# A change to a kernel

A Trainium2 kernel in raw Bass. Each change is traced through the code before it is run; then its result is given, and at the end why.

## The inputs

From the reference program:

~~~python
D_MODEL = 1024
BATCH = 1
SEQ = 512
DEPTH = 1
HEAD_DIM = 64
NORM_EPS = 1e-6
RWKV_HEADS = 8
RWKV_WIDTH = RWKV_HEADS * HEAD_DIM
LORA_DECAY = 64
LORA_AAA = 64
LORA_GATE = 128
RWKV_COLS = 3 * RWKV_WIDTH + LORA_DECAY + LORA_AAA + LORA_GATE
RWKV_SPLITS = (RWKV_WIDTH, 2 * RWKV_WIDTH, 3 * RWKV_WIDTH,
               3 * RWKV_WIDTH + LORA_DECAY, 3 * RWKV_WIDTH + LORA_DECAY + LORA_AAA)
RWKV_GN_EPS = 64e-5
CONV_WIDTH = 512
CONV_K = 3
CONV_COLS = 3 * CONV_WIDTH
ATTN_GROUPS = ((128, 1), (512, 4), (2048, 16))
HEADS_PER_GROUP = 4
ATTN_HEADS = HEADS_PER_GROUP * len(ATTN_GROUPS)
ATTN_WIDTH = ATTN_HEADS * HEAD_DIM
ATTN_COLS = 3 * ATTN_WIDTH
ATTN_OUT_WIDTH = HEADS_PER_GROUP * HEAD_DIM
ALIBI_MAX_EXP = 8.0
N_BRANCH = 3
GATE_COLS = N_BRANCH * D_MODEL
IN_COLS = RWKV_COLS + CONV_COLS + ATTN_COLS + GATE_COLS
IN_SPLITS = (RWKV_COLS, RWKV_COLS + CONV_COLS, RWKV_COLS + CONV_COLS + ATTN_COLS)
D_FF = ((8 * D_MODEL + 767) // 768) * 256
~~~

The reference program's inputs, by name, type and shape:

~~~text
x: float32 [1, 512, 1024]
norm_mix_pre: float32 [1, 1024]
norm_mix_post: float32 [1, 1024]
norm_ffn_pre: float32 [1, 1024]
norm_ffn_post: float32 [1, 1024]
w_in: float32 [1, 1024, 8704]
rwkv_mu: float32 [1, 1792]
rwkv_w0: float32 [1, 512]
rwkv_w_up: float32 [1, 64, 512]
rwkv_a0: float32 [1, 512]
rwkv_a_up: float32 [1, 64, 512]
rwkv_g_up: float32 [1, 128, 512]
rwkv_k_k: float32 [1, 512]
rwkv_k_a: float32 [1, 512]
rwkv_r_k: float32 [1, 8, 64]
rwkv_ln_w: float32 [1, 512]
rwkv_ln_b: float32 [1, 512]
conv_w: float32 [1, 3, 512]
w_branch: float32 [1, 1280, 1024]
w_out: float32 [1, 1024, 1024]
w_ffn_in: float32 [1, 1024, 5632]
w_ffn_out: float32 [1, 2816, 1024]
~~~

## The kernel

This version passes the check below. Parts that the changes do not touch are left out, as marked.

~~~python
import math
from contextlib import ExitStack
import concourse.bass as bass
from concourse import mybir
def hybrid_layer(nc, x, norm_mix_post, norm_ffn_pre, norm_ffn_post, w_in, rwkv_w_up, rwkv_a_up, rwkv_g_up,
                 rwkv_ln_w, rwkv_ln_b, w_branch, w_out, w_ffn_in, w_ffn_out, x_t, channel_params, out, spill):
    F = mybir.dt.float32
    R = mybir.dt.float32r
    I32 = mybir.dt.int32
    ALU = mybir.AluOpType
    ACT = mybir.ActivationFunctionType
    AX = mybir.AxisListType.X
    P = 128
    SEQ, D = x.shape[1], x.shape[2]
    NT = SEQ // P
    KT = D // P
    HD = 64
    RW = rwkv_ln_w.shape[1]
    NH = RW // HD
    NJ = RW // P
    CW = 512
    CJ = CW // P
    HG, NG, NK = 4, 3, 2
# ... lines 24 to 32 left out
    CONV_T = 0
# ... lines 34 to 40 left out
    PITCH = SEQ + PAD
    LEVELS = 6
    SC = 256
    SLOT = KT * SC
# ... lines 45 to 47 left out
    LO_PARTS = 4
    S_REST = N_RWKV + NT * PER_T
    N_LEFT = N_WIN - S_REST
    N_MERGE, N_OUT, N_FIN, N_FOUT = D // SC, KT // 2, FT, FT // 2
    S_ATT = N_WIN + 1
# ... lines 53 to 59 stand in the diff
    C_MU = 0
    C_W0 = C_MU + RT
    C_A0 = C_W0 + NJ
# ... lines 63 to 66 left out
    C_PRE = C_CONV + 3 * CJ
    C_FPRE = C_PRE + KT
    N_PARAMS = C_FPRE + KT
    N_UNSCALED = 5
# ... lines 71 to 75 left out
    with ExitStack() as ctx:
# ... lines 77 to 83 left out
        w_raw = fixed("w_raw", [P, 2, SLOT])
        w_hi = fixed("w_hi", [P, 2, SLOT], R)
        w_lo = fixed("w_lo", [P, 2, SLOT], R)
        AT_A = top[0]
        a_hi = fixed("a_hi", [P, KT, SEQ], R)
        a_lo = fixed("a_lo", [P, KT, SEQ], R)
# ... lines 90 to 105 left out
        def arena(name, shape, offset, dt=F):
            assert ARENA + offset + size(shape) <= nc.sbuf_usable_end, (name, offset)
            return nc.alloc_sbuf_tensor_at(name, shape, dt, offset=ARENA + offset), offset + size(shape)
# ... lines 109 to 113 left out
        AT_Q = up32(ATT_T * PITCH * 4)
        y_c, AT_TAIL = arena("y_c", [P, 2, SEQ], AT_YC)
        causal, _ = arena("causal", [P, 2, P], AT_Q)
        wide_mask, _ = arena("wide_mask", [P, LEVELS, HD], AT_Q + 4 * 2 * P)
# ... lines 118 to 127 left out
        bias_win, _ = arena("bias_win", [P, HG, 2 * P], AT_YC)
# ... lines 129 to 137 left out
        skip_f, _ = arena("skip_f", [P, P], AT_ROWS + 4 * 2 * NJ * P)
        weights, _ = arena("weights", [P, NK, SEQ], AT_TAIL)
# ... lines 140 to 145 left out
        yb_lo, _ = arena("yb_lo", [P, CJ, PITCH], CONV_T * PITCH4, R)
# ... lines 147 to 160 left out
        wt, _ = arena("wt", [P, NH, HD], o)
        cum, o = arena("cum", [P, NJ, P], e)
        tt, _ = arena("tt", [P, NH, HD], e)
# ... lines 164 to 166 left out
        qb, _ = arena("qb", [P, NH, HD // 2], o)
        sq, o = arena("sq", [P, NJ, P], e)
        xs, _ = arena("xs", [P, NH, HD], e)
# ... lines 170 to 180 left out
        y_a, _ = arena("y_a", [P, NJ, SEQ], (o + 512 + 511) // 512 * 512)
# ... lines 182 to 196 left out
        BLK, HALF = KT // 2 * P, SEQ // 2
# ... lines 198 to 205 left out
        AT_FORM = lambda i: 4 * FT * SEQ + i * 4 * KT * HALF
        x1, _ = arena("x1", [P, NT, D], o)
        squares, row_at = arena("squares", [P, D], AT_FORM(S3))
        row, _ = arena("row", [P, D], row_at)
        gain_ffn, _ = arena("gain_ffn", [P, D], AT_FORM(A22))
        f_hi, f_lo = [], []
        for i in range(2):
            t, o = arena(f"f_hi_{i}", [P, 2, SEQ], AT_FORM(i), R)
            f_hi.append(t)
            t, o = arena(f"f_lo_{i}", [P, 2, SEQ], o, R)
            f_lo.append(t)
        a_norm, _ = arena("a_norm", [P, KT, SEQ], 4 * SEQ * 6)
        s_raw, _ = arena("s_raw", [P, 4, KT // 2, HALF], 4 * SEQ * 14)
        f_gate = nc.alloc_sbuf_tensor_at("f_gate", [P, SEQ], F, offset=AT_RUN)
        f_sig = nc.alloc_sbuf_tensor_at("f_sig", [P, SEQ], F, offset=AT_RUN + 4 * SEQ)
        def turned_over(name, shape, offset, dt=F):
            assert offset + size(shape) <= 2 * 4 * KT * SEQ
            return nc.alloc_sbuf_tensor_at(name, shape, dt, offset=AT_A + offset), offset + size(shape)
        late_hi, o = turned_over("late_hi", [P, 2, 3 * BLK], 0, R)
        late_lo, o = turned_over("late_lo", [P, 2, 3 * BLK], o, R)
        t4_raw, o = turned_over("t4_raw", [P, BLK], o)
        gate_1, o = turned_over("gate_1", [P, HALF], o)
# ... lines 228 to 233 stand in the diff
        t12_second, _ = arena("t12_second", [P, 2 * BLK], 4 * SEQ * 16)
        x1_wide, o = arena("x1_wide", [P, NT, D], 0)
        z_gained, o = arena("z_gained", [P, 2, D], o)
        ps = ctx.enter_context(nc.psum_tensor("ps", [P, 8, SEQ], F))
# ... lines 238 to 242 left out
        def sem(name):
            return ctx.enter_context(nc.semaphore(name))
        raw_loaded = [sem("raw_loaded_even"), sem("raw_loaded_odd")]
        hi_ready, lo_ready, slot_used = sem("hi_ready"), sem("lo_ready"), sem("slot_used")
        piece_loaded = [sem(f"piece_loaded_{i}") for i in range(len(PIECES))]
        second_loaded = [sem(f"second_loaded_{i}") for i in range(len(PIECES) - 1)] + [raw_loaded[1]]
# ... lines 249 to 294 left out
        y_std, y_ready, y_turned, y_a_ready = Signal("y_std"), Signal("y_ready"), Signal("y_turned"), Signal("y_a_ready")
# ... lines 296 to 304 left out
        class Later:
            def __init__(self, earlier, used):
                self.sem, self.base = earlier, used
# ... lines 308 to 313 stand in the diff
        form_hi_ready = after_turns(gate_ready)
        form_lo_made = after_turns(z_done)
        b_hi_made = after_turns(g_done)
        b_lo_made = after_turns(z_ready)
        t1_made = after_turns(sig_ready)
        t2_made = after_turns(sums_run)
        t3_made = after_turns(exps_ready)
        t4_made = after_turns(kk_ready)
        t12_hi_made = after_turns(sq_ready)
        t12_lo_made = after_turns(ssq_done)
        t4_hi_made = after_turns(ssq_ready)
        t4_lo_made = after_turns(norm_ready)
# ... lines 326 to 331 stand in the diff
        u2_done = after_turns(pairs_ready)
        c12_done = after_turns(halves_ready)
        u3_done = after_turns(cross_done)
        c21_done = after_turns(cross_ready)
        p1_kept = after_turns(w_done)
        q5_kept = after_turns(w_ready)
        y_less = after_turns(y_mid)
        sig1_ready = after_turns(y_sq)
        sig2_ready = after_turns(y_var)
        gate1_made = after_turns(y_std)
        f1_made = after_turns(y_turned)
        gate2_made = after_turns(u_done)
        up2_made = after_turns(s_done)
        SPILLED = [16 * sum(1 for n in range(N_RWKV, N_WIN) if (n - N_RWKV) % 2 == b) for b in range(2)]
        block = ctx.enter_context(nc.Block())
        def cols(j0, n=1, lo=PAD, width=SEQ):
            return proj[:, j0:j0 + n, lo:lo + width]
# ... lines 349 to 352 left out
            return ap.rearrange("p (i r) -> p r i", r=STRIDE)
        def unsort(ap):
            return ap.rearrange("p (r i) -> p i r", r=STRIDE)
# ... lines 356 to 362 stand in the diff
        FOUR_TILES = [(i + NH // 2 * a, half) for i in range(NH // 2) for half in range(2) for a in range(2)]
        lands = lambda h, half: half if h < NH // 2 else 1 - half
        LANDED = [(0, slice(0, NH // 2), slice(0, P), slice(0, P))] + [
# ... lines 366 to 407 left out
        a_block = {A11: a_norm[:, K1, EARLY], A12: a_norm[:, K2, EARLY], A22: a_norm[:, K2, LATE]}
# ... lines 409 to 411 left out
        mix_buf = lambda s: (S_FOUT + s) % 2
        x_bank = lambda s: (4, 1, 5)[s % 3]
        y_mix_bank = lambda s: 6 + s % 2
        z_mix_bank = lambda s: 2 + s % 2
# ... lines 416 to 421 stand in the diff
        row_ones = chunk_run[:, 0:P]
        z_of = lambda t: ps[:, 2 * t:2 * t + 2].rearrange("p a b -> p (a b)")
        def turn_bank(t, half):
# ... lines 425 to 427 left out
        class Chain:
            def __init__(self, eng, s):
                self.eng, self.sem, self.base, self.k, self.per, self.turn = eng, s, 0, 0, 0, 0
            def link(self, ins):
                self.k += 1
                ins.then_inc(self.sem, 1)
                self.eng.wait_ge(self.sem, self.turn * self.per + self.base + self.k)
# ... lines 435 to 442 left out
        def _(sp):
# ... lines 444 to 447 left out
            wd = w_ffn_out[0].rearrange("(n k p) c -> n p k c", p=P, k=2)
            def load(n, parts):
                b = par(n)
                if not (isinstance(n, int) and n < 2):
                    sp.wait_ge(lo_ready, lo_of(n - 2))
                for dst, src in parts:
                    sp.dma_start(dst, src).then_inc(raw_loaded[b], 16)
            def par(n):
                return par.b
            half8 = lambda b: w_raw[:, b].rearrange("p (k c) -> p k c", k=KT)
            half2 = lambda b: w_raw[:, b].rearrange("p (k c) -> p k c", k=2)
# ... lines 459 to 519 left out
            for m in range(N_OUT):
                par.b = (S_OUT + m) % 2
                load(S_OUT + m, [(half2(par.b), wo[m])])
                if m == 0:
                    sp.wait_ge(slot_used, S_ATT + 1)
                    sp.dma_start(x_in[:], x[0].rearrange("(t p) d -> p t d", p=P)).then_inc(xin_loaded, 16)
                    sp.dma_start(gain_mix[:], norm_mix_post.broadcast_to((P, D))).then_inc(gains_loaded, 16)
                if m == 1:
                    sp.wait_ge(slot_used, S_OUT)
                    sp.wait_ge(pair_merged, N_MERGE)
                    sp.dma_start(gain_pre[:], norm_ffn_pre.broadcast_to((P, D))).then_inc(gains_loaded, 16)
            wf2 = w_ffn_in[0].rearrange("(k p) (half n c) -> n half p k c", p=P, c=P, half=2)
# ... lines 532 to 538 stand in the diff
                if s == 0:
                    sp.wait_ge(late_lo_first.sem, late_lo_first.base + 1)
                else:
# ... lines 542 to 548 stand in the diff
                for half in range(2):
                    sp.dma_start(dst[:, half], wf2[N_PLAIN + s, half]).then_inc(mix_loaded[s % 2].sem, 16)
            for m in range(N_FOUT):
# ... lines 552 to 558 stand in the diff
            sp.wait_ge(out_stored, 16 * NT)
        def raw_value(n, i=None, stride=2):
            extra = sum(1 for m in range(S_FIN, min(n + 1, S_FOUT)) if m % 2 == n % 2)
            value = 16 * (n // 2 + n % 2 + extra)
            if i is None:
                return value
            return i * (stride // 2 * (32 if n >= S_FIN else 16)) + value
        @block.gpsimd
        def _(pool):
# ... lines 568 to 570 left out
            def low(n, b):
                pool.wait_ge(hi_ready, n + 1)
                for q in range(LO_PARTS):
                    c = slice(q * SLOT // LO_PARTS, (q + 1) * SLOT // LO_PARTS)
                    g.tensor_tensor(w_lo[:, b, c], w_raw[:, b, c], w_hi[:, b, c].bitcast(F), ALU.subtract).then_inc(lo_ready, 1)
            for i, (k0, k1) in enumerate(PIECES):
# ... lines 577 to 579 left out
                else:
                    pool.wait_ge(hi_ready, 1)
                g.tensor_tensor(w_lo[:, 0, c], w_raw[:, 0, c], w_hi[:, 0, c].bitcast(F),
                                ALU.subtract).then_inc(piece_lo_ready if k1 < KT else lo_ready, 1 if k1 < KT else LO_PARTS)
# ... lines 584 to 603 left out
            pool.wait_ge(lo_ready, lo_of(1))
# ... lines 605 to 636 left out
            pool.wait_ge(y_a_ready.sem, NT)
# ... lines 638 to 648 left out
            with pool.Fori(S_REST // 2 + 1, (S_FIN + 1) // 2, 1) as i:
                for b in range(2):
                    low(i * 2 + b, b)
            def b_low(s):
                b = mix_buf(s)
                pool.wait_ge(b_hi_made.sem, b_hi_made.base + s + 1)
                g.tensor_tensor(w_lo[:, b, 0:2 * BLK], w_raw[:, b, 0:2 * BLK], w_hi[:, b, 0:2 * BLK].bitcast(F),
                                ALU.subtract).then_inc(b_lo_made.sem, 1)
            def t12_low(s):
                b = mix_buf(s)
                pool.wait_ge(t12_hi_made.sem, t12_hi_made.base + s + 1)
                g.tensor_tensor(w_lo[:, b, 2 * BLK:], t12_of(s)[:], w_hi[:, b, 2 * BLK:].bitcast(F),
                                ALU.subtract).then_inc(t12_lo_made.sem, 1)
            def late_low(s):
                pool.wait_ge(late_neg_made.sem, late_neg_made.base + s)
# ... lines 664 to 673 stand in the diff
            t12_low(1)
            late_low(1)
            for n in range(N_MIX - 2):
# ... lines 677 to 679 left out
            low(S_FOUT, S_FOUT % 2)
            with pool.Fori((S_FOUT + 1) // 2, N_SLOTS // 2, 1) as i:
                for b in range(2):
                    low(i * 2 + b, b)
        @block.scalar
        def _(act):
# ... lines 686 to 688 left out
            def high(n, loaded, b):
                act.wait_ge(raw_loaded[b], loaded)
                if not (isinstance(n, int) and n < 2):
                    act.wait_ge(slot_used, n - 1)
                s.copy(w_hi[:, b], w_raw[:, b]).then_inc(hi_ready, 1)
            def root_mean_square(src, junk, c, root, squared, n, done):
                s.activation(junk, src, ACT.Square, accum_out=stat[:, c:c + 1]).then_inc(squared, 1)
                act.wait_ge(squared, n)
                s.activation(stat[:, root:root + 1], stat[:, c:c + 1], ACT.Sqrt, bias=stat[:, S_EPS:S_EPS + 1],
                             scale=1.0 / D).then_inc(done, 1)
            def z_root_of(t, turn, slots):
                if t < NT - 1:
                    act.wait_ge(z_tile_done, turn * (NT - 1) + t + 1)
                else:
                    act.wait_ge(slot_used, slots)
# ... lines 704 to 707 left out
            def high_turned(t):
                for half in range(2):
                    act.wait_ge(turned, 2 * t + half + 1)
                    s.copy(a_hi[:, 4 * half:4 * half + 4, t * P:(t + 1) * P], turned_half(t, half)).then_inc(h_hi_ready, 1)
# ... lines 712 to 714 left out
            for i, (k0, k1) in enumerate(PIECES):
                act.wait_ge(piece_loaded[i], 32)
                c = slice(k0 * SC, k1 * SC)
                s.copy(w_hi[:, 0, c], w_raw[:, 0, c]).then_inc(piece_hi_ready if k1 < KT else hi_ready, 1)
                for k in range(k0, k1):
                    s.activation(b_hi[:, k], x_ct[:, k], ACT.Copy,
                                 scale=params[:, C_PRE + k:C_PRE + k + 1]).then_inc(b_hi_ready, 1)
                act.wait_ge(second_loaded[i], 16)
                s.copy(w_hi[:, 1, c], w_raw[:, 1, c]).then_inc(second_hi_ready if k1 < KT else hi_ready, 1)
# ... lines 724 to 730 left out
            s.activation(rstd_x[:], ps[:, 6], ACT.Sqrt, bias=stat[:, S_EPS:S_EPS + 1], scale=1.0 / D).then_inc(root_x_ready, 1)
            high(3, raw_value(3), 1)
            for i in range(NT):
# ... lines 734 to 736 left out
                s.copy(a_hi[:, 2 * i:2 * i + 2], x_ct[:, 2 * i:2 * i + 2]).then_inc(a_hi_ready, 1)
# ... lines 738 to 740 left out
            def rwkv(T):
# ... lines 742 to 746 left out
                def evacuate(q):
# ... lines 748 to 753 left out
                    else:
                        act.wait_ge(slot_used, T * PER_T + (N_RWKV + k + 1))
# ... lines 756 to 759 left out
                    else:
                        s.copy(spill_buf[:, b, half], ps[:, 6 + half]).then_inc(spill_copied, 1)
# ... lines 762 to 790 left out
                s.activation(cum[:], cum[:], ACT.Exp, scale=DECAY).then_inc(exps_ready.sem, 1)
# ... lines 792 to 838 left out
                dst = y_a[:].rearrange("p j (t c) -> p j t c", c=P)[:, :, T]
# ... lines 840 to 843 left out
                last.then_inc(y_a_ready.sem, 1)
# ... lines 845 to 851 left out
            def keep(i):
# ... lines 853 to 857 left out
                else:
                    act.wait_ge(slot_used, n + 1)
                s.copy(spill_buf[:, b, half], ps[:, LEFT_BANK[i]]).then_inc(spill_copied, 1)
# ... lines 861 to 874 left out
            def turned_copy(u):
# ... lines 876 to 879 left out
                s.copy(pt_buf[:, u % 2, 0:n], ps[:, 4:6].rearrange("p a b -> p (a b)")[:, 0:n]).then_inc(probs_t_ready, 1)
            act.wait_ge(conv_step, 5)
            act.wait_ge(y_a_ready.sem, NT)
            for t in range(2 * NJ):
                s.copy(y_hi(t), y_part(t)).then_inc(y_hi_ready, 1)
# ... lines 885 to 921 left out
            for t in range(2 * NJ, BT):
                act.wait_ge(y_c_ready, t - 2 * NJ + 1)
                s.copy(y_hi(t), y_part(t)).then_inc(y_hi_ready, 1)
# ... lines 925 to 929 left out
            for g in range(N_MERGE):
# ... lines 931 to 934 left out
                s.copy(a_hi[:, 2 * g:2 * g + 2], merged[:, 2 * g:2 * g + 2]).then_inc(merged_ready, 1)
# ... lines 936 to 939 left out
            z_root_of(0, 0, S_FIN)
            z_root_of(1, 0, S_FIN)
            high_turned(0)
            high(S_FIN, raw_value(S_FIN), S_FIN % 2)
            high_turned(1)
            z_root_of(2, 0, S_FIN)
            z_root_of(3, 0, S_FIN)
            high_turned(2)
            high(S_FIN + 1, raw_value(S_FIN + 1), (S_FIN + 1) % 2)
            high_turned(3)
            for t in range(NT):
                x1_root_of(t)
            def plain_sigmoid(n):
                act.wait_ge(f_gate_ready, n + 1)
# ... lines 954 to 959 stand in the diff
                else:
                    act.wait_ge(s_made.sem, s_made.base + (S1, S2, S3, RS).index(f) + 1)
                s.copy(form_hi[f][:], form_raw(f)).then_inc(form_hi_ready.sem, 1)
            def b_high(m):
                b = mix_buf(m)
                act.wait_ge(mix_loaded[m % 2].sem, mix_loaded[m % 2].base + 32 * (m // 2 + 1))
                if m < 2:
                    act.wait_ge(slot_used, S_FOUT + m - 1)
                else:
                    act.wait_ge(c11_done.sem, c11_done.base + m - 1)
                s.copy(w_hi[:, b, 0:2 * BLK], w_raw[:, b, 0:2 * BLK]).then_inc(b_hi_made.sem, 1)
            def t12_high(m):
# ... lines 972 to 974 left out
                if m == 1:
                    act.wait_ge(slot_used, S_FOUT)
                s.copy(w_hi[:, mix_buf(m), 2 * BLK:], t12_of(m)[:]).then_inc(t12_hi_made.sem, 1)
# ... lines 978 to 997 stand in the diff
                    act.wait_ge(f_read, N_PLAIN - 1)
                else:
                    act.wait_ge(gate1_made.sem, gate1_made.base + m - 1)
                s.copy(c11_ps(m), x_ps(m)).then_inc(p1_kept.sem, 1)
            def keep_q5(m):
                act.wait_ge(q5_done.sem, q5_done.base + m + 1)
                if m < 2:
                    act.wait_ge(slot_used, S_FOUT)
                else:
                    act.wait_ge(up2_made.sem, up2_made.base + m - 1)
                s.copy(q5_sb[:, m % 2], y_ps(m)).then_inc(q5_kept.sem, 1)
# ... lines 1009 to 1013 left out
            def sigmoid_2(m):
                act.wait_ge(c21_done.sem, c21_done.base + m + 1)
                if m > 0:
                    act.wait_ge(f_act_ready, N_PLAIN + m)
                s.activation(gate_2[:], x_ps(m), ACT.Sigmoid).then_inc(sig2_ready.sem, 1)
            def f_high(m):
                act.wait_ge(f_act_ready, 2 * m + 2)
                if m >= 2:
                    act.wait_ge(slot_used, S_FOUT + m - 1)
                else:
                    freed = (p1_done, q5_done)[m]
                    act.wait_ge(freed.sem, freed.base + N_MIX)
                s.copy(f_hi[m % 2][:], f_all[:, 2 * m:2 * m + 2]).then_inc(f_hi_ready, 1)
# ... lines 1027 to 1059 stand in the diff
                if n == 0:
                    keep_p1(1)
                if n + 2 < N_MIX:
                    b_high(n + 2)
                if 0 < n < N_MIX - 1:
                    keep_p1(n + 1)
                if n + 2 < N_MIX:
                    t12_high(n + 2)
                else:
# ... lines 1069 to 1076 stand in the diff
                else:
                    f_high(n + 2 - N_MIX)
            sigmoid_2(N_MIX - 1)
            for m in range(2, N_FOUT):
                high(S_FOUT + m, raw_value(S_FOUT + m), (S_FOUT + m) % 2)
# ... lines 1082 to 1089 left out
        def _(dve):
# ... lines 1091 to 1093 left out
            def add_normed(t, xin, gain, dst, done):
# ... lines 1095 to 1098 left out
                v.tensor_tensor(dst[:, t], xin[:, t], row[:], ALU.add).then_inc(done, 1)
# ... lines 1100 to 1104 left out
            for k in range(KT):
# ... lines 1106 to 1108 left out
                for i, (k0, k1) in enumerate(PIECES):
                    if k == k1 - 1:
# ... lines 1111 to 1113 left out
                        else:
                            dve.wait_ge(hi_ready, 2)
                            dve.wait_ge(lo_ready, lo_of(0))
                        v.tensor_tensor(w_lo[:, 1, c], w_raw[:, 1, c], w_hi[:, 1, c].bitcast(F),
                                        ALU.subtract).then_inc(second_lo_ready if k1 < KT else lo_ready, 1 if k1 < KT else LO_PARTS)
            link(v.memset(proj[:, 0:RT, 0:PAD], 0.0))
            for k in range(1, KT):
# ... lines 1121 to 1123 left out
                v.tensor_tensor(sq_sum[:], sq_sum[:], sq_x[:, k % 2], ALU.add).then_inc(sq_added, 1)
# ... lines 1125 to 1127 left out
            def unscaled_out(n):
                dve.wait_ge(slot_used, n + 1)
                bank = 2 * (n % 3)
                v.tensor_tensor(cols(2 * n, 2), ps[:, bank:bank + 2], rstd_x[:].unsqueeze(1).broadcast_to((P, 2, SEQ)),
                                ALU.mult).then_inc(proj_out, 1)
            def low_part(i):
                dve.wait_ge(a_hi_ready, i + 1)
                k = slice(2 * i, 2 * i + 2)
                v.tensor_tensor(a_lo[:, k], x_ct[:, k], a_hi[:, k].bitcast(F), ALU.subtract).then_inc(a_lo_ready, 1)
# ... lines 1137 to 1193 left out
            for n in range(2, N_RWKV):
                if n < N_UNSCALED:
                    unscaled_out(n)
                else:
                    dve.wait_ge(slot_used, n + 1)
# ... lines 1199 to 1237 left out
            def rwkv(T):
# ... lines 1239 to 1242 left out
                def par(c, n=NJ):
                    return over(params[:, c:c + n], (P, n, P))
                need(xm_ready)
                v.tensor_tensor(kk[:], k_, par(C_KK), ALU.mult).then_inc(kk_ready.sem, 1)
# ... lines 1247 to 1284 left out
                v.tensor_tensor(rk[:], rk[:], par(C_RK), ALU.mult).then_inc(rk_ready.sem, 1)
# ... lines 1286 to 1305 left out
                v.tensor_tensor(first(0), first(0), qb[:].rearrange("p h (n b) -> p (h n) b", b=1),
                                ALU.add).then_inc(pairs_ready.sem, 1)
# ... lines 1308 to 1315 left out
                for lv in range(1, LEVELS - 1):
# ... lines 1317 to 1325 left out
                    for a, hs, to, landed in LANDED:
                        dst = first_half[lv](tt[to, hs]).rearrange("p h n b -> p (h n) b")
# ... lines 1328 to 1369 left out
                v.tensor_scalar(small[:, 48:48 + NH], small[:, 48:48 + NH], 1.0 / HD, GN_EPS, ALU.mult, ALU.add).then_inc(y_var.sem, 1)
# ... lines 1371 to 1386 left out
            def keep_values(t0, bank):
                for t in range(t0, t0 + 2):
                    dve.wait_ge(v_turned, t + 1)
                    v.tensor_copy(cols(ATT_T + 2 * AJ + t)[:, 0], ps[:, bank + t - t0]).then_inc(v_ready, 1)
# ... lines 1391 to 1423 left out
            def low_parts(t0, t1):
                for t in range(t0, t1):
                    dve.wait_ge(y_hi_ready, t + 1)
                    v.tensor_tensor(y_lo(t), y_part(t), y_hi(t).bitcast(F), ALU.subtract).then_inc(y_lo_ready, 1)
# ... lines 1428 to 1456 left out
            for j in range(2):
# ... lines 1458 to 1461 left out
                v.tensor_tensor(y_c[:, j], y_c[:, j], term, ALU.add).then_inc(y_c_ready, 1)
            dve.wait_ge(y_c_ready, 2)
            low_parts(2 * NJ, BT)
            for k in range(KT):
# ... lines 1466 to 1468 left out
                else:
                    dve.wait_ge(slot_used, S_ATT + 1)
                v.tensor_tensor(merged[:, k], ps[:, k % 4], g_att[:, k], ALU.mult).then_inc(att_merged, 1)
            dve.wait_ge(att_merged, KT)
            for g in range(N_MERGE):
                dve.wait_ge(slot_used, S_MERGE[g] + 1)
# ... lines 1475 to 1485 left out
                v.tensor_tensor(a_lo[:, 2 * g:2 * g + 2], pair, a_hi[:, 2 * g:2 * g + 2].bitcast(F), ALU.subtract).then_inc(a_lo_ready, 1)
# ... lines 1487 to 1499 left out
            def widened(t):
                dve.wait_ge(z_root, t + 1)
                for half in range(2):
                    c = slice(half * SEQ, (half + 1) * SEQ)
                    v.scalar_tensor_tensor(out=x1_wide[:, t, c], in0=x_gained[:, t, c], scalar=sigma(t), in1=z_gained[:, t % 2, c],
                                           op0=ALU.mult, op1=ALU.add).then_inc(wide_ready, 1)
            def low_turned(t):
                for half in range(2):
# ... lines 1508 to 1510 left out
                    v.tensor_tensor(a_lo[:, k, c], turned_half(t, half), a_hi[:, k, c].bitcast(F), ALU.subtract).then_inc(h_lo_ready, 1)
            def z_to_x1(t):
                link(v.tensor_tensor(x1[:, t], z_of(t), gain_mix[:], ALU.mult))
            def x1_of(t):
                link(v.reciprocal(z_rstd(t), sigma(t)))
                v.scalar_tensor_tensor(out=x1[:, t], in0=x1[:, t], scalar=z_rstd(t), in1=x_in[:, t],
                                       op0=ALU.mult, op1=ALU.add).then_inc(x1_ready, 1)
# ... lines 1518 to 1536 left out
            x1_of(3)
            for t in range(NT):
                dve.wait_ge(x1_root, t + 1)
# ... lines 1540 to 1550 stand in the diff
                bank = (S_FIN + n) % 2 * 2
                dve.wait_ge(slot_used, n + S_FIN + 1)
                v.tensor_tensor(f_gate[:], ps[:, bank], row_scale[:], ALU.mult).then_inc(f_gate_ready, 1)
                v.tensor_tensor(f_all[:, n], ps[:, bank + 1], row_scale[:], ALU.mult).then_inc(f_read, 1)
                dve.wait_ge(f_read, n + 1)
                link(v.tensor_tensor(f_all[:, n], f_all[:, n], f_gate[:], ALU.mult))
                dve.wait_ge(silu_sig, n + 1)
                v.tensor_tensor(f_all[:, n], f_all[:, n], f_sig[:], ALU.mult).then_inc(f_act_ready, 1)
                dve.wait_ge(f_act_ready, n + 1)
            def norm(j):
                k = slice(2 * j, 2 * j + 2)
                v.tensor_tensor(a_norm[:, k], a_norm[:, k], row_scale[:].unsqueeze(1).broadcast_to((P, 2, SEQ)),
                                ALU.mult).then_inc(a_normed.sem, 1)
            def form_low(f):
                dve.wait_ge(form_hi_ready.sem, form_hi_ready.base + FORM_ORDER.index(f) + 1)
                v.tensor_tensor(form_lo[f][:], form_raw(f), form_hi[f][:].bitcast(F), ALU.subtract).then_inc(form_lo_made.sem, 1)
            def mixed_forms():
# ... lines 1568 to 1574 left out
                v.tensor_tensor(s_block[RS], s_block[S2], a_block[A12], ALU.add).then_inc(s_made.sem, 1)
            def raw_block(s, i):
                return w_raw[:, mix_buf(s), i * BLK:(i + 1) * BLK]
            def t12(s):
                dve.wait_ge(mix_loaded[s % 2].sem, mix_loaded[s % 2].base + 32 * (s // 2 + 1))
                if s > 2:
                    dve.wait_ge(t12_lo_made.sem, t12_lo_made.base + s)
                    dve.wait_ge(t4_made.sem, t4_made.base + s)
                t = t12_of(s)
                v.tensor_tensor(t[:, 0:BLK], raw_block(s, 0), raw_block(s, 2), ALU.add).then_inc(t1_made.sem, 1)
                dve.wait_ge(t1_made.sem, t1_made.base + s + 1)
                v.tensor_tensor(t[:, BLK:], t[:, 0:BLK], raw_block(s, 3), ALU.add).then_inc(t2_made.sem, 1)
            def t3(s):
                v.tensor_tensor(raw_block(s, 2), raw_block(s, 2), raw_block(s, 3), ALU.add).then_inc(t3_made.sem, 1)
            def t4(s):
                dve.wait_ge(t2_made.sem, t2_made.base + s + 1)
                if s > 2:
                    dve.wait_ge(t4_lo_made.sem, t4_lo_made.base + s)
# ... lines 1593 to 1603 stand in the diff
                v.tensor_tensor(gate_1[:], c11_ps(s), gate_1[:], ALU.mult).then_inc(gate1_made.sem, 1)
            def less_u2(s):
                dve.wait_ge(u2_done.sem, u2_done.base + s + 1)
                dve.wait_ge(q5_kept.sem, q5_kept.base + s + 1)
                v.tensor_tensor(y_ps(s), q5_sb[:, s % 2], x_ps(s), ALU.subtract).then_inc(y_less.sem, 1)
            def act_1(s):
                dve.wait_ge(c12_done.sem, c12_done.base + s + 1)
                dve.wait_ge(gate1_made.sem, gate1_made.base + s + 1)
                v.tensor_tensor(f_all[:, N_PLAIN + s, EARLY], y_ps(s), gate_1[:], ALU.mult).then_inc(f1_made.sem, 1)
            def up_of_2(s):
                dve.wait_ge(u3_done.sem, u3_done.base + s + 1)
                if s > 0:
                    dve.wait_ge(f_act_ready, N_PLAIN + s)
                v.tensor_tensor(up_2[:], q5_sb[:, s % 2], x_ps(s), ALU.subtract).then_inc(up2_made.sem, 1)
            def act_2(s):
# ... lines 1619 to 1623 left out
                v.tensor_tensor(f_all[:, N_PLAIN + s, LATE], up_2[:], gate_2[:], ALU.mult).then_inc(f_act_ready, 1)
            def f_low(m):
                dve.wait_ge(f_hi_ready, m + 1)
# ... lines 1627 to 1664 stand in the diff
                if n + 2 < N_MIX:
                    t12(n + 2)
                    t3(n + 2)
                act_2(n - 1)
                if n + 1 < N_MIX:
                    t4_low(n + 1)
                if n + 2 < N_MIX:
                    t4(n + 2)
                act_1(n)
                up_of_2(n)
                if n + 2 >= N_MIX:
                    f_low(n + 2 - N_MIX)
            act_2(N_MIX - 1)
# ... lines 1678 to 1683 left out
        def _(pe):
            t_ = nc.tensor
            def three(dst, w0, w1, a0, a1, first, last):
                t_.matmul(dst, w0, a0, start=first, stop=False)
                t_.matmul(dst, w0, a1, start=False, stop=False)
# ... lines 1689 to 1702 stand in the diff
                wh = w_hi[:, b].rearrange("p (k c) -> p k c", k=2)
                wl = w_lo[:, b].rearrange("p (k c) -> p k c", k=2)
                s_ = slice(t * P, (t + 1) * P)
                for k in ks:
                    for half in range(2):
                        if not ready:
                            part_ready(n, 2 * k + half)
                        c = slice(half * SEQ, (half + 1) * SEQ)
                        last = three(ps[:, 2 * t + half], ahi(k)[:, s_], alo(k)[:, s_], wh[:, k, c], wl[:, k, c],
# ... lines 1712 to 1733 left out
            for i, (k0, k1) in enumerate(PIECES):
                if k1 < KT:
                    pe.wait_ge(piece_lo_ready, i + 1)
                else:
                    pe.wait_ge(lo_ready, lo_of(0))
# ... lines 1739 to 1744 left out
            last.then_inc(slot_used, 1)
            late = range(PIECES[TOGETHER][0], KT)
            pe.wait_ge(lo_ready, lo_of(1))
            first_slots(1, late, range(2)).then_inc(slot_used, 1)
            pe.wait_ge(sq_added, KT - 1)
            t_.matmul(ps[:, 6], all_ones[:], sq_sum[:], start=True, stop=True).then_inc(sum_done, 1)
            for n in range(2, N_RWKV):
# ... lines 1752 to 1755 left out
                ahi, alo = (b_hi, b_lo) if n < N_UNSCALED else (a_hi, a_lo)
                by_channel(n, n % 2, 2 * (n % 3), ahi, alo).then_inc(slot_used, 1)
            pe.wait_ge(consts_ready, 1)
            pe.wait_ge(ups_loaded, 48)
            def rwkv(T):
# ... lines 1761 to 1768 left out
                def fill_steps(count):
                    for _ in range(count):
# ... lines 1771 to 1782 left out
                        if kt == KT - 1 and step == 2:
                            last.then_inc(slot_used if half else first_tile, 1)
# ... lines 1785 to 1916 left out
            def fill_left(count):
                for _ in range(count):
# ... lines 1919 to 1933 left out
                    if kt == KT - 1 and step == 2:
                        last.then_inc(slot_used if half else first_tile, 1)
# ... lines 1936 to 1941 left out
            def scores(p):
# ... lines 1943 to 1945 left out
                for n in range(NT):
                    for gi in ((0,) if kind == 0 else (1, 2)):
                        for e in range(2):
# ... lines 1949 to 1952 left out
                            dst = ps[:, 2 * e + c0 // SEQ, c0 % SEQ:c0 % SEQ + width]
# ... lines 1954 to 1979 left out
            pe.wait_ge(y_a_ready.sem, NT)
# ... lines 1981 to 2050 left out
            merge(0, MERGE[4:]).then_inc(slot_used, 1)
# ... lines 2052 to 2055 left out
            for m in range(KT):
# ... lines 2057 to 2063 left out
                last.then_inc(att_tile_done if m < KT - 1 else slot_used, 1)
            for g in range(1, N_MERGE):
                merge(g, MERGE).then_inc(slot_used, 1)
# ... lines 2067 to 2069 left out
            for m in range(N_OUT - 2):
# ... lines 2071 to 2075 left out
                last.then_inc(slot_used, 1)
# ... lines 2077 to 2085 left out
            out_unit(m - 1, 3).then_inc(slot_used, 1)
# ... lines 2087 to 2089 left out
            out_unit(m, 3).then_inc(slot_used, 1)
# ... lines 2091 to 2111 left out
            first_ffn(late, 1, range(KT)).then_inc(slot_used, 1)
            n, par = S_FIN + 1, (S_FIN + 1) % 2
            by_channel(n, par, 2 * par, a_hi, a_lo, (0,))
            pe.wait_ge(diag_ready, NT)
            for t in range(NT):
                last = t_.matmul(ps[:, 4, t * P:(t + 1) * P], row_ones, row_diag[:, t], start=True, stop=True)
            last.then_inc(rows_spread, 1)
# ... lines 2119 to 2125 stand in the diff
                    t_.matmul(dst, hi[:, c], form_hi[f][:, k], start=first and k == 0, stop=False, skip_group_check=not first)
                    t_.matmul(dst, hi[:, c], form_lo[f][:, k], start=False, stop=False, skip_group_check=not first)
                    last = t_.matmul(dst, lo[:, c], form_hi[f][:, k], start=False, stop=k == KT // 2 - 1, skip_group_check=not first)
                return last
            def early_product(s, dst, i, f, first=False):
# ... lines 2131 to 2137 stand in the diff
            def p1(s):
                form_ready(s, A11)
# ... lines 2140 to 2142 left out
                else:
                    pe.wait_ge(f_read, N_PLAIN if s == 1 else 2)
# ... lines 2145 to 2194 left out
            pe.wait_ge(gate1_made.sem, gate1_made.base + N_MIX)
# ... lines 2196 to 2198 left out
            pe.wait_ge(gate2_made.sem, gate2_made.base + N_MIX - 1)
            ffn_out(0, 0, True)
            c21(s)
            pe.wait_ge(f1_made.sem, f1_made.base + N_MIX)
            ffn_out(0, 3, True)
            pe.wait_ge(gate2_made.sem, gate2_made.base + N_MIX)
            ffn_out(0, 2, True).then_inc(slot_used, 1)
            for m in range(1, N_FOUT):
# ... lines 2207 to 2211 left out
                last.then_inc(slot_used, 1)
# ... lines 2213 to 2234 left out
~~~

## The check

Each version is built for the chip and then run in the instruction-level simulator with its race detector on. The run must end, and the outputs must be finite and agree with the reference within bounds. A version can fail by a data race, a semaphore race, a deadlock, NaN or inf, wrong values, a read of memory that it has not written, or a refusal by the build. The simulator fills memory that was never written with NaN and refuses most reads of bytes that still belong to an earlier tile.

## Change 1, to the kernel above

~~~diff
--- before.py
+++ after.py
@@ -53,7 +53,7 @@
     S_MERGE = [N_WIN] + [S_ATT + g for g in range(1, N_MERGE)]
     S_OUT = N_WIN + N_MERGE + 1
     S_FIN = S_OUT + N_OUT
-    N_PLAIN = 6
+    N_PLAIN, N_SUMMED = 6, 3
     N_MIX = N_FIN - N_PLAIN
     S_FOUT = S_FIN + N_PLAIN
     N_SLOTS = S_FOUT + N_FOUT
@@ -228,6 +228,8 @@
         gate_2, o = turned_over("gate_2", [P, HALF], o)
         up_2, o = turned_over("up_2", [P, HALF], o)
         q5_sb, o = turned_over("q5_sb", [P, 2, HALF], o)
+        first_late_hi, _ = arena("first_late_hi", [P, 3 * BLK], 4 * SEQ * 8, R)
+        first_late_lo, _ = arena("first_late_lo", [P, 3 * BLK], 4 * SEQ * 11, R)
         t12_raw = nc.alloc_sbuf_tensor_at("t12_raw", [P, 2 * BLK], F, offset=AT_RUN)
         t4_first, _ = arena("t4_first", [P, 2, BLK], 4 * SEQ * 18)
         t12_first, _ = arena("t12_first", [P, 2 * BLK], 4 * SEQ * 14)
@@ -308,6 +310,7 @@
         def after_turns(signal):
             return Later(signal.sem, NT * signal.per)
         mix_loaded = [Later(second_loaded[i], 16) for i in range(2, 4)]
+        plain_lo_landed = [[sem(f"plain_lo_landed_{b}_{half}") for half in range(2)] for b in range(2)]
         late_lo_landed = [Later(sem(f"late_lo_landed_{i}"), 0) for i in range(2)]
         a_normed = after_turns(xm_ready)
         s_made = after_turns(lora_ready)
@@ -326,6 +329,7 @@
         late_hi_made = after_turns(ops_ready)
         late_neg_made = after_turns(g_ready)
         late_lo_first = after_turns(rk_ready)
+        plain_neg = after_turns(y_a_ready)
         p1_done = after_turns(toks_done)
         q5_done = after_turns(toks_ready)
         c11_done = after_turns(bonus_done)
@@ -356,7 +360,7 @@
         def token_blocks(ap):
             return ap.rearrange("p (i r) -> p i r", r=STRIDE)
         def lo_of(n, q=LO_PARTS - 1):
-            return n * LO_PARTS + (q + 1)
+            return (n - N_SUMMED * (n >= S_FOUT)) * LO_PARTS + (q + 1)
         def over(ap, shape):
             return ap.unsqueeze(2).broadcast_to(shape)
         TILES = [((i + NH // 2 * half) % NH, half) for i in range(NH) for half in range(2)]
@@ -416,6 +420,11 @@
         x_ps = lambda s: ps[:, x_bank(s), 0:HALF]
         y_ps = lambda s: ps[:, y_mix_bank(s), 0:HALF]
         c11_ps = lambda s: ps[:, z_mix_bank(s), 0:HALF]
+        def lo_summed(eng, n, halves=(0, 1)):
+            for half in halves:
+                eng.wait_ge(plain_lo_landed[(S_FIN + n) % 2][half], 16 * ((n - N_PLAIN + N_SUMMED) // 2 + 1))
+        late_hi_of = lambda s: first_late_hi[:] if s == 0 else late_hi[:, s % 2]
+        late_lo_of = lambda s: first_late_lo[:] if s == 0 else late_lo[:, s % 2]
         t12_of = lambda s: (t12_first, t12_second)[s] if s < 2 else t12_raw
         t4_of = lambda s: t4_first[:, s] if s < 2 else t4_raw[:]
         row_diag = lora_up[:].rearrange("p (t c) -> p t c", t=NT)
@@ -532,7 +541,12 @@
             for n in range(N_PLAIN):
                 par.b = (S_FIN + n) % 2
                 dst = w_raw[:, par.b].rearrange("p (k half c) -> p k half c", k=KT, half=2)
-                load(S_FIN + n, [(dst[:, :, 0], wf2[n, 0]), (dst[:, :, 1], wf2[n, 1])])
+                if n == N_PLAIN - 1:
+                    lo_summed(sp, n - 2)
+                    for half in range(2):
+                        sp.dma_start(dst[:, :, half], wf2[n, half]).then_inc(raw_loaded[par.b], 16)
+                else:
+                    load(S_FIN + n, [(dst[:, :, 0], wf2[n, 0]), (dst[:, :, 1], wf2[n, 1])])
             def mix_raw_free(s):
                 sp.wait_ge(b_lo_made.sem, b_lo_made.base + s + 1)
                 sp.wait_ge(t4_made.sem, t4_made.base + s + 1)
@@ -542,7 +556,7 @@
                     sp.wait_ge(late_lo_landed[s % 2].sem, late_lo_landed[s % 2].base + 16 * ((s + 1) // 2))
             for s in range(N_MIX):
                 if s < 2:
-                    sp.wait_ge(lo_ready, lo_of(S_FOUT + s - 2))
+                    lo_summed(sp, N_PLAIN + s - 2)
                 else:
                     mix_raw_free(s - 2)
                 dst = w_raw[:, mix_buf(s)].rearrange("p (half k c) -> p half k c", k=KT, half=2)
@@ -552,7 +566,9 @@
                 par.b = (S_FOUT + m) % 2
                 if m < 2:
                     mix_raw_free(N_MIX - 2 + m)
-                load(S_FOUT + m, [(half2(par.b), wd[m])])
+                    sp.dma_start(half2(par.b), wd[m]).then_inc(raw_loaded[par.b], 16)
+                else:
+                    load(S_FOUT + m, [(half2(par.b), wd[m])])
                 if m == 1:
                     sp.wait_ge(c21_done.sem, c21_done.base + N_MIX)
                     sp.dma_start(gain_ffn[:], norm_ffn_post.broadcast_to((P, D))).then_inc(gain_ffn_loaded, 16)
@@ -664,10 +680,15 @@
                 pool.dma_start(late_lo[:, s % 2, 0:2 * BLK], w_raw[:, mix_buf(s), 2 * BLK:],
                                accum_op=ALU.add).then_inc(late_lo_landed[s % 2].sem, 16)
             low(S_FIN + 1, (S_FIN + 1) % 2)
+            def sum_low(n):
+                b = (S_FIN + n) % 2
+                for half in range(2):
+                    c = slice(half * SLOT // 2, (half + 1) * SLOT // 2)
+                    pool.wait_ge(plain_neg.sem, plain_neg.base + 2 * (n - N_PLAIN + N_SUMMED) + half + 1)
+                    pool.dma_start(w_lo[:, b, c], w_raw[:, b, c], accum_op=ALU.add).then_inc(plain_lo_landed[b][half], 16)
             low(S_FIN + 2, (S_FIN + 2) % 2)
-            low(S_FIN + 3, (S_FIN + 3) % 2)
-            low(S_FIN + 4, (S_FIN + 4) % 2)
-            low(S_FIN + 5, (S_FIN + 5) % 2)
+            for n in range(N_PLAIN - N_SUMMED, N_PLAIN):
+                sum_low(n)
             b_low(0)
             t12_low(0)
             b_low(1)
@@ -954,6 +975,15 @@
                 s.activation(f_sig[:], f_gate[:], ACT.Sigmoid).then_inc(silu_sig, 1)
             def plain_high(n):
                 high(S_FIN + n, raw_value(S_FIN + n), (S_FIN + n) % 2)
+            def plain_high_and_neg(n):
+                b = (S_FIN + n) % 2
+                act.wait_ge(raw_loaded[b], raw_value(S_FIN + n))
+                act.wait_ge(slot_used, S_FIN + n - 1)
+                for half in range(2):
+                    c = slice(half * SLOT // 2, (half + 1) * SLOT // 2)
+                    last = s.copy(w_hi[:, b, c], w_raw[:, b, c])
+                    s.activation(w_lo[:, b, c], w_raw[:, b, c], ACT.Copy, scale=-1.0).then_inc(plain_neg.sem, 1)
+                last.then_inc(hi_ready, 1)
             def form_high(f):
                 if f in a_block:
                     act.wait_ge(a_normed.sem, a_normed.base + (2 if f == A11 else 4))
@@ -978,20 +1008,20 @@
             def late_high(m):
                 b = mix_buf(m)
                 act.wait_ge(t3_made.sem, t3_made.base + m + 1)
-                if m < 2:
+                if m == 1:
                     act.wait_ge(slot_used, S_FOUT)
-                else:
+                elif m > 1:
                     act.wait_ge(u3_done.sem, u3_done.base + m - 1)
-                s.copy(late_hi[:, m % 2, 0:2 * BLK], w_raw[:, b, 2 * BLK:]).then_inc(late_hi_made.sem, 1)
+                s.copy(late_hi_of(m)[:, 0:2 * BLK], w_raw[:, b, 2 * BLK:]).then_inc(late_hi_made.sem, 1)
                 if m > 0:
                     s.activation(late_lo[:, m % 2, 0:2 * BLK], w_raw[:, b, 2 * BLK:], ACT.Copy, scale=-1.0).then_inc(late_neg_made.sem, 1)
             def t4_high(m):
                 act.wait_ge(t4_made.sem, t4_made.base + m + 1)
-                if m < 2:
+                if m == 1:
                     act.wait_ge(slot_used, S_FOUT)
-                else:
+                elif m > 1:
                     act.wait_ge(c21_done.sem, c21_done.base + m - 1)
-                s.copy(late_hi[:, m % 2, 2 * BLK:], t4_of(m)).then_inc(t4_hi_made.sem, 1)
+                s.copy(late_hi_of(m)[:, 2 * BLK:], t4_of(m)).then_inc(t4_hi_made.sem, 1)
             def keep_p1(m):
                 act.wait_ge(p1_done.sem, p1_done.base + m + 1)
                 if m < 2:
@@ -1027,33 +1057,34 @@
             def first_out_high(m):
                 act.wait_ge(u2_done.sem, u2_done.base + N_MIX - 1 + m)
                 high(S_FOUT + m, raw_value(S_FOUT + m), (S_FOUT + m) % 2)
+            plain_high(2)
             plain_sigmoid(0)
-            plain_high(2)
+            plain_high_and_neg(3)
+            plain_sigmoid(1)
             form_high(A11)
-            plain_sigmoid(1)
-            plain_high(3)
             form_high(A12)
             form_high(A22)
             plain_sigmoid(2)
-            plain_high(4)
+            plain_high_and_neg(4)
             form_high(S1)
             form_high(S2)
             form_high(S3)
             form_high(RS)
             plain_sigmoid(3)
-            plain_high(5)
+            plain_high_and_neg(5)
+            b_high(0)
             plain_sigmoid(4)
-            b_high(0)
             t12_high(0)
+            late_high(0)
+            t4_high(0)
             b_high(1)
             plain_sigmoid(5)
             keep_p1(0)
-            late_high(0)
             t12_high(1)
             keep_q5(0)
             sigmoid_1(0)
-            t4_high(0)
             late_high(1)
+            t4_high(1)
             for n in range(N_MIX):
                 if n > 0:
                     sigmoid_1(n)
@@ -1069,8 +1100,9 @@
                     first_out_high(n + 2 - N_MIX)
                 if n > 0:
                     sigmoid_2(n - 1)
+                if 0 < n < N_MIX - 1:
+                    t4_high(n + 1)
                 if n + 1 < N_MIX:
-                    t4_high(n + 1)
                     keep_q5(n + 1)
                 if n + 2 < N_MIX:
                     late_high(n + 2)
@@ -1540,11 +1572,13 @@
                 link(v.tensor_tensor(x_root(t), x_root(t), sigma(t), ALU.mult))
                 link(v.reciprocal(x_root(t), x_root(t)))
                 v.tensor_scalar(row_diag[:, t], ident[:], x_root(t), None, ALU.mult).then_inc(diag_ready, 1)
+            def recombined(j0, j1):
+                for j in range(j0, j1):
+                    k = slice(2 * j, 2 * j + 2)
+                    last = v.tensor_tensor(a_norm[:, k], a_hi[:, k].bitcast(F), a_lo[:, k].bitcast(F), ALU.add)
+                link(last)
             dve.wait_ge(h_lo_ready, 2 * NT)
-            for j in range(KT // 2):
-                k = slice(2 * j, 2 * j + 2)
-                last = v.tensor_tensor(a_norm[:, k], a_hi[:, k].bitcast(F), a_lo[:, k].bitcast(F), ALU.add)
-            link(last)
+            recombined(0, 2)
             dve.wait_ge(rows_spread, 1)
             link(v.tensor_copy(row_scale[:], ps[:, 4]))
             def plain_act(n):
@@ -1593,11 +1627,11 @@
                 v.tensor_tensor(t4_of(s), t12_of(s)[:, BLK:], raw_block(s, 1), ALU.add).then_inc(t4_made.sem, 1)
             def t4_low(s):
                 dve.wait_ge(t4_hi_made.sem, t4_hi_made.base + s + 1)
-                v.tensor_tensor(late_lo[:, s % 2, 2 * BLK:], t4_of(s), late_hi[:, s % 2, 2 * BLK:].bitcast(F),
+                v.tensor_tensor(late_lo_of(s)[:, 2 * BLK:], t4_of(s), late_hi_of(s)[:, 2 * BLK:].bitcast(F),
                                 ALU.subtract).then_inc(t4_lo_made.sem, 1)
             def first_late_low():
                 dve.wait_ge(late_hi_made.sem, late_hi_made.base + 1)
-                v.tensor_tensor(late_lo[:, 0, 0:2 * BLK], w_raw[:, mix_buf(0), 2 * BLK:], late_hi[:, 0, 0:2 * BLK].bitcast(F),
+                v.tensor_tensor(late_lo_of(0)[:, 0:2 * BLK], w_raw[:, mix_buf(0), 2 * BLK:], late_hi_of(0)[:, 0:2 * BLK].bitcast(F),
                                 ALU.subtract).then_inc(late_lo_first.sem, 1)
             def gate_of_1(s):
                 dve.wait_ge(sig1_ready.sem, sig1_ready.base + s + 1)
@@ -1627,38 +1661,39 @@
                 v.tensor_tensor(f_lo[m % 2][:], f_all[:, 2 * m:2 * m + 2], f_hi[m % 2][:].bitcast(F),
                                 ALU.subtract).then_inc(f_lo_ready, 1)
             plain_act(0)
+            recombined(2, 4)
             norm(0)
             norm(1)
             plain_act(1)
             norm(2)
             norm(3)
             form_low(A11)
+            plain_act(2)
             mixed_forms()
             form_low(A12)
-            plain_act(2)
             form_low(A22)
+            plain_act(3)
             for f in (S1, S2, S3, RS):
                 form_low(f)
-            plain_act(3)
             dve.wait_ge(form_lo_made.sem, form_lo_made.base + N_FORMS)
             t12(0)
             t3(0)
             t4(0)
             plain_act(4)
+            first_late_low()
+            t4_low(0)
             t12(1)
             t3(1)
             t4(1)
             plain_act(5)
-            first_late_low()
+            t12(2)
             gate_of_1(0)
             less_u2(0)
-            t4_low(0)
-            t12(2)
             t3(2)
+            t4(2)
+            t4_low(1)
             act_1(0)
             up_of_2(0)
-            t4(2)
-            t4_low(1)
             for n in range(1, N_MIX):
                 gate_of_1(n)
                 less_u2(n)
@@ -1689,14 +1724,17 @@
                 return t_.matmul(dst, w1, a0, start=False, stop=last)
             def part_ready(n, q):
                 pe.wait_ge(lo_ready, lo_of(n, q))
-            def by_channel(n, b, bank, ahi, alo, col_tiles=(0, 1)):
+            def by_channel(n, b, bank, ahi, alo, col_tiles=(0, 1), summed=None):
                 wh = w_hi[:, b].rearrange("p (k c) -> p k c", k=KT)
                 wl = w_lo[:, b].rearrange("p (k c) -> p k c", k=KT)
                 for m in col_tiles:
                     c = slice(m * P, (m + 1) * P)
                     for k in range(KT):
-                        if m == 0 and k % 2 == 0:
-                            part_ready(n, k // 2)
+                        if summed is None:
+                            if m == 0 and k % 2 == 0:
+                                part_ready(n, k // 2)
+                        elif m == 0 and k % (KT // 2) == 0:
+                            lo_summed(pe, summed, (k // (KT // 2),))
                         last = three(ps[:, bank + m], wh[:, k, c], wl[:, k, c], ahi[:, k], alo[:, k], k == 0, k == KT - 1)
                 return last
             def by_token(n, b, ahi, alo, first, final, t, ks=(0, 1), ready=False):
@@ -2119,7 +2157,8 @@
             by_channel(n, par, 2 * par, a_hi, a_lo, (1,)).then_inc(slot_used, 1)
             for n in range(2, N_PLAIN):
                 pe.wait_ge(f_read, n - 1)
-                by_channel(n + S_FIN, (S_FIN + n) % 2, 2 * ((S_FIN + n) % 2), a_hi, a_lo).then_inc(slot_used, 1)
+                by_channel(n + S_FIN, (S_FIN + n) % 2, 2 * ((S_FIN + n) % 2), a_hi, a_lo,
+                           summed=n if n >= N_PLAIN - N_SUMMED else None).then_inc(slot_used, 1)
             def block_product(dst, hi, lo, at, f, first):
                 for k in range(KT // 2):
                     c = slice(at + k * P, at + (k + 1) * P)
@@ -2131,7 +2170,7 @@
                 b = mix_buf(s)
                 return block_product(dst, w_hi[:, b], w_lo[:, b], i * BLK, f, first)
             def late_product(s, dst, i, f):
-                return block_product(dst, late_hi[:, s % 2], late_lo[:, s % 2], i * BLK, f, False)
+                return block_product(dst, late_hi_of(s), late_lo_of(s), i * BLK, f, False)
             def form_ready(s, f):
                 if s == 0:
                     pe.wait_ge(form_lo_made.sem, form_lo_made.base + FORM_ORDER.index(f) + 1)
~~~

### Trace

1. Diff in order.
   - Constants: `N_SUMMED = 3`.
   - Arena: `first_late_hi` at 4*SEQ*8 and `first_late_lo` at 4*SEQ*11.
   - Semaphores: four `plain_lo_landed`; `plain_neg` reuses `y_a_ready`.
   - `lo_of` subtracts 3 slots from S_FOUT on. Helpers `lo_summed`, `late_hi_of` and `late_lo_of` are added.
   - SP: waits for plain load 5, mix loads 0 and 1, and FOUT loads 0 and 1.
   - Pool: `low` of S_FIN+3..5 becomes `sum_low`, accumulating DMAs into `w_lo`.
   - ACT: `plain_high_and_neg`, late waits, new order.
   - DVE: `recombined` split, new order, t4/late lows through the new helpers.
   - PE: `by_channel(..., summed)` and `late_product` through the helpers.

2. Numbers. D_FF = 2816, so FT = N_FIN = 22 and N_MIX = 16. IN_COLS = 8704 gives N_WIN = 34, so S_OUT = 39, S_FIN = 43, S_FOUT = 49, N_SLOTS = 60. Plain n = 3, 4, 5 use buffers 0, 1, 0; mix s = 0, 1 use buffers 1, 0.

3. `lo_of` counts. Pool runs `low` through slot 45, leaving `lo_ready` at 46*4 = 184. Slots 46..48 add nothing. lo_of(49, 0) = 46*4+1 = 185, and `low(S_FOUT)` takes 184 to 188. FOUT load m=2 waits lo_of(49) = 188, which matches.

4. Could `n >= S_FOUT` meet a loop register? `load` guards with `isinstance(n, int)`, so n may be symbolic in SP lines that are left out. The printed callers of `lo_of` use Python ints; the Pool Fori bodies call `low`, which does not use `lo_of`. The deciding SP lines are not printed, so this stays a residual risk.

5. `hi_ready`: `last` is the second `w_hi` copy, so it gets one increment per summed slot. Before slot 49 the total is 49, and `low(49)` waits for 50.

6. Value of the low part. `w_lo` is float32r, so the ACT write with scale -1 rounds to -hi; adding raw gives raw - hi. `late_low` has the same form, with F source, R destination and accumulation issued on Pool. The Trainium skill's DMA page gives accumulation to SWDGE, which Pool is.

7. `plain_neg` values. `y_a_ready` is waited at NT and incremented once a turn, so the base is 4. For n=3 the waits are +1 and +2, n=4 +3 and +4, n=5 +5 and +6; ACT makes six increments in that order. No other printed `after_turns` uses `y_a_ready`. PE and Pool pass their NT waits long before slot 46, on whose chain the first new increment depends.

8. Landed semaphores. n=3: (0)//2+1 gives 16 on b=0. n=4: 1//2+1 gives 16 on b=1. n=5: 2//2+1 gives 32 on b=0. Can DMAs for n=3 and n=5 share a semaphore in flight? ACT n=5 waits `slot_used` 47, meaning slot 46 is consumed, which needed both n=3 halves at 16. They never overlap, and each half has its own semaphore.

9. Does PE read `w_hi` unordered, now that no `low` waits for `hi_ready` for the summed slots? ACT runs copy half, then neg half with its increment; the ACT queue is strict FIFO, as the Trainium skill's PSUM page says. The neg's increment covers the copy, Pool waits on it, and PE waits on the DMA. Halves are 1024 elements, k 0..3 and 4..7, and PE waits at k=0 and k=4. These agree.

10. Overwrites of `w_lo` and `w_raw`. The neg write for n waits `slot_used` S_FIN+n-1, so slot n-2 of the same buffer is consumed. The SP load of n=5 waits both landed halves of n=3; mix 0 waits n=4; mix 1 waits n=5. Each landing follows the ACT reads of raw. FOUT loads 0 and 1 drop the `lo_ready` wait, yet `mix_raw_free(14)` and `(15)` precede them.

11. New late buffers. 3*BLK*4 = 6144 bytes is three 2048-byte rows: hi is rows 8..10, lo rows 11..13. `a_norm` is rows 6..13, `s_raw` 14..21, `t12_first` 14..15, `t4_first` 18..19. Is `a_norm` still read when `late_high(0)` writes? It waits `t3_made` 1, and DVE runs `t3(0)` after `form_lo_made` reaches N_FORMS. ACT form copies and DVE mixed forms are behind it.

12. Does f_all overwrite these too soon? Row 8 is s=2, first written by `act_1(2)` in DVE iteration n=2. In n=1 DVE ran `act_2(0)`, whose gate follows `sigmoid_2(0)` and its `c21_done` wait; `up_of_2(0)` waited `u3_done`. The old reuse waits show that late blocks 0 and 1 end at u3 and t4's at c21. Both reads of s=0 are over.

13. `late_hi[:, 0]` is first written at m=2. ACT already passed `slot_used` S_FOUT at m=1, so `a_hi`/`a_lo` are dead. `t4(2)` moves up and writes `t4_raw` in that region, but `plain_act(5)` waited slot_used 49 just before. `t12(2)` writes `t12_raw` over f_gate/f_sig; `plain_act(5)` closed with its `f_act_ready` wait, after `silu_sig`.

14. Recombination. `recombined(0,2)` and `(2,4)` each end in `link`. `norm(0)` reads k 0..1 and `norm(2)` k 4..5, both after. `a_hi` and `a_lo` stay whole until slot 48 is consumed.

15. Cycle hunt, early part. ACT A12 and A22 need `a_normed` +4, and norm(2), norm(3) come before `plain_act(2)` on DVE, so sigmoid 2 is reachable. S1..RS need `mixed_forms`, which comes before `plain_act(3)`. `plain_high_and_neg(5)` needs slot 46, whose PE wait is f_read 2, from act 1. `b_high(0)` needs slot 47, with f_read 3 from act 2; act 4 then gets sigmoid 4.

16. Cycle hunt, middle. `first_late_low` and `t4_low(0)` wait on ACT `late_high(0)` and `t4_high(0)`, which need `t3(0)` and `t4(0)`, all before `plain_act(4)`. `t12(2)` before `gate_of_1(0)` needs mix load 2, hence b_lo 1, t4 1 and `late_lo_first`: all earlier. `t4_low(1)` needs ACT `t4_high(1)` after `sigmoid_1(0)`, which `gate_of_1(0)` needed already. In the loop, ACT n=1 `t4_high(2)` waits c21_done +1, and the printed DVE side has `t4(2)` done. PE lines 2145 to 2194 are left out, so its order within s is not checked.

17. `t4_high` coverage: m = 0 and 1 before the loop, then n = 1..14 gives m = 2..15. That is sixteen increments, as `t4_low` expects.

18. Weighing. No printed line yields a race, a wrong count or a cycle. The riskiest new access is the write of `first_late_hi` over `a_norm`, closed by `dve.wait_ge(form_lo_made.sem, form_lo_made.base + N_FORMS)` ahead of `t3(0)`. What remains is `lo_of` with a symbolic slot, and the unseen PE order. The forecast is a pass.

Verdict before the run: it passes the check (chance of passing: 77 in 100).

### Result

The version passed the check.

## Why change 1 passed

A near version deadlocked:

~~~text
DeadlockException: Deadlock detected!
simulate(): machine quiescent with 34 timeline(s) still parked — deadlock:
  core 0 I-1893: parked on SemWait { wait: SyncWait { sync_type: semaphore, id: 101, ant_name: Some("raw_loaded_odd"), wait_mode: sem_ge_imm, wait_value: Some(448), wait_reg: None }, receive_overhead_ns: 4 }
  core 0 I-3575: parked on SemWait { wait: SyncWait { sync_type: semaphore, id: 224, ant_name: Some("y_var"), wait_mode: sem_ge_imm, wait_value: Some(18), wait_reg: None }, receive_overhead_ns: 7 }
[cut]
~~~

From that version to this one:

~~~diff
--- before.py
+++ after.py
@@ -567,5 +567,7 @@
                 if m < 2:
                     mix_raw_free(N_MIX - 2 + m)
-                load(S_FOUT + m, [(half2(par.b), wd[m])])
+                    sp.dma_start(half2(par.b), wd[m]).then_inc(raw_loaded[par.b], 16)
+                else:
+                    load(S_FOUT + m, [(half2(par.b), wd[m])])
                 if m == 1:
                     sp.wait_ge(c21_done.sem, c21_done.base + N_MIX)
~~~

The change stops Pool from running `low` for slots 46 to 48, so those slots no longer add to `lo_ready`. Every remaining wait on that semaphore must allow for this. `low` through slot 45 leaves it at 46*4 = 184, and `low(S_FOUT)` would raise it to 188.

In the near version, FOUT load 0 still went through `load`, whose `sp.wait_ge(lo_ready, lo_of(n - 2))` asks for lo_of(47). Since 47 is below S_FOUT, nothing is subtracted and the wait is for 192. Load 1 would ask for 196. The value 188 itself needs `high(S_FOUT)`, which needs load 0, so the cycle closes.

The message fits. `raw_value(49)` is 16*(24+1+3) = 448, the parked `raw_loaded_odd` wait, likely ACT in `first_out_high(0)`. That call precedes `sigmoid_2(13)`, and DVE's likely `act_2(13)` waits for `y_var` 4+14 = 18. The message as cut does not show the SP wait.

This version issues loads 0 and 1 directly with `sp.dma_start(half2(par.b), wd[m])`. `mix_raw_free(N_MIX - 2 + m)` already protects the raw buffer. Load 2 returns to `load` with lo_of(49) = 188, which `low(S_FOUT)` supplies. The deciding rule is in the code: a wait must be for a value that its increments can reach.

On a chip. No chip run of this version is shown, and a pass in the simulator leaves that open.

The trace in hindsight. The forecast was right. Step 3 decided the later counts: 184, then 188, with load 2 waiting for 188. Step 10 saw that loads 0 and 1 "drop the `lo_ready` wait", but checked only that the raw buffer was free. It never computed 192 and 196, the values the dropped waits would have needed.

Step 12 is right in "first written by `act_1(2)` in DVE iteration n=2": `act_1(2)` writes the EARLY half of that row in n=2, and `act_2(2)` follows in n=3. Its conclusion stands, because `act_2(0)` ran in n=1.

Step 12 also guesses where f_all lies, and steps 4 and 16 name left-out SP and PE lines. The pass settles those doubts for the simulator.

To carry over. When some slots stop incrementing a cumulative semaphore, recompute every remaining wait on it, especially those that look back n - 2 slots across the boundary of the formula. Where such a wait is removed instead, check that another wait still protects the buffer.
